# A change to a kernel

A Trainium2 kernel in raw Bass. Each change is traced through the code before it is run; then its result is given, and at the end why.

## The inputs

From the reference program:

~~~python
D_MODEL = 1024
BATCH = 1
SEQ = 256
DEPTH = 2
N_MIXERS = 2
D_PLE = 256
D_FF = 2816
RMS_EPS = 1e-6
SSD_EXPAND = 2
SSD_D_INNER = SSD_EXPAND * D_MODEL
SSD_HEAD_DIM = 64
SSD_HEADS = SSD_D_INNER // SSD_HEAD_DIM
SSD_GROUPS = 8
SSD_D_STATE = 128
SSD_CONV = 5
SSD_CHUNK = 128
SSD_BC = SSD_GROUPS * SSD_D_STATE
SSD_CONV_DIM = SSD_D_INNER + 4 * SSD_BC
SSD_IN_DIM = SSD_D_INNER + SSD_CONV_DIM + 2 * SSD_HEADS
GRID_W = 64
NA_HEAD_DIM = 64
NA_HEADS = D_MODEL // NA_HEAD_DIM
NA_WIN_ROWS = 8
NA_WIN_COLS = 16
NA_QBLOCK_COLS = 16
NA_KBLOCK_COLS = NA_QBLOCK_COLS + NA_WIN_COLS
NA_RPB_ROWS = 2 * NA_WIN_ROWS - 1
NA_RPB_COLS = 2 * NA_WIN_COLS - 1
N_SSD_LAYERS = (DEPTH + 1) // 2
N_NA_LAYERS = DEPTH // 2
DEPTH_2 = 1
HEAD_DIM = 64
N_HEADS_SB = 8
N_HEADS_FOX = 8
N_HEADS_MOBA = 8
BRANCH_WIDTH = 8 * HEAD_DIM
N_BRANCH = 3
D_FF_2 = 4 * D_MODEL
Q_BLOCK = 128
MOBA_BLOCK = 256
MOBA_TOPK = 3
MOBA_Q_CHUNK = 32
NEG_INF = -1e30
FORGET_BIAS_INIT = 2.0
def setup_inputs(seed=0):
    out = dict(first_inputs(seed))
    for name, value in second_inputs(seed + 1).items():
        if name != "x":
            out[name + "_2"] = value
    return out
def setup_inputs(seed=0):
    import zlib
    import numpy as np
    out = dict(_drawn_inputs(seed))
    spreads = {}
    factors = {'ffn1_norm': 4.668,
     'ffn2_norm': 7.13,
     'ple_norm': 27.648,
     'ple_post_norm': 21.557,
     'ssd_d': 7.285,
     'ssd_norm': 4.05,
     'na_q_norm': 24.889,
     'na_k_norm': 28.426,
     'na_rpb': 64.0,
     'norm_mix_2': 7.272,
     'norm_mlp_2': 17.704,
     'norm_final_2': 7.432,
     'b_forget_2': 2.8}
    for name, (base, spread) in spreads.items():
        noise = np.random.default_rng([zlib.crc32(name.encode()), seed]).standard_normal(out[name].shape)
        drawn = base * np.exp(spread * noise) if base else spread * noise
        out[name] = __import__('jax').numpy.asarray(drawn.astype(out[name].dtype))
    for name, factor in factors.items():
        out[name] = (out[name] * factor).astype(out[name].dtype)
    return out
~~~

## The kernel

This version passes the check below. Parts that the changes do not touch are left out, as marked.

~~~python
from contextlib import ExitStack
import numpy as np
import concourse.bass as bass
from concourse import mybir
F32 = mybir.dt.float32
F32R = mybir.dt.float32r
ALU = mybir.AluOpType
ACT = mybir.ActivationFunctionType
AX = mybir.AxisListType.X
P = 128
D = 1024
EPS = 1e-6
BIG = 1e30
NRAW, NSPL = 4, 3
TILE = 2048
C_ID, C_U, C_LO, C_SU, C_SL, C_NLO = (128 * i for i in range(6))
C_REL = 768
C_CM = C_REL + 384
C_NA = C_CM + 128
C_ONE = C_NA + 64
C_NEG = C_ONE + 1
C_HALF = C_NEG + 1
NCST = C_HALF + 2
NORMS = ["ffn1_norm", "mix_norm", "ffn2_norm", "ple_norm"]
PR_N = 0
PR_MIX2, PR_MLP2 = 64, 72
PR_SSD = 80
PR_CW = 96
PR_CB = PR_CW + 240
PR_QN = PR_CB + 48
PR_KN = PR_QN + 1
NPRM = PR_KN + 1
# ... lines 33 to 53 left out
class Queue:
    def __init__(self, name):
        self.name, self.items, self.count = name, [], 0
    def __call__(self, fn, *waits, inc=True):
        self.items.append((fn, [w for w in waits if w is not None], inc))
        if inc:
            self.count += 1
        return (self.name, self.count)
    def emit(self, eng, sems):
        met = {}
        for fn, waits, inc in self.items:
            for name, value in waits:
                if met.get(name, 0) < value:
                    eng.wait_ge(sems[name], value)
                    met[name] = value
            done = fn()
            if inc:
                done.then_inc(sems[self.name], 1)
def program(nc, dr, mem, banks, order):
    T, V, A, G = Queue("T"), Queue("V"), Queue("A"), Queue("G")
    S, AD = Queue("S"), A
    sems_used = {}
    found = []
    def mm(out, lhsT, rhs, *w, start, stop, inc=False, skip=False):
        return T(lambda: nc.tensor.matmul(out, lhsT, rhs, start=start, stop=stop, skip_group_check=skip), *w, inc=inc)
    def tr(out, in_, *w, inc=False):
        return T(lambda: nc.tensor.transpose(out, in_, ident), *w, inc=inc)
    def act(out, in_, func, *w, **kw):
        return A(lambda: nc.scalar.activation(out, in_, func, **kw), *w)
    def tt(q, out, a, b, op, *w):
        e = nc.vector if q is V else nc.gpsimd
        return q(lambda: e.tensor_tensor(out, a, b, op), *w)
    def ts(q, out, a, s1, s2, op0, op1, *w):
        e = nc.vector if q is V else nc.gpsimd
        if op1 is None:
            return q(lambda: e.tensor_scalar(out, a, s1, None, op0), *w)
        return q(lambda: e.tensor_scalar(out, a, s1, s2, op0, op1), *w)
    def stt(out, a, s, b, op0, op1, *w):
        return V(lambda: nc.vector.scalar_tensor_tensor(out, a, s, b, op0, op1), *w)
    def f(x):
        return x.bitcast(F32)
    def dma(q, name, out, in_, *w):
        e = nc.sync if q is S else nc.scalar if q is A else nc.gpsimd
        sems_used[name] = sems_used.get(name, 0) + 16
        q(lambda: e.dma_start(out, in_).then_inc(dr["sems"][name], 16), *w, inc=False)
        return (name, sems_used[name])
    cst, prm, hwb = mem["cst"], mem["prm"], mem["hwb"]
# ... lines 101 to 107 left out
    U, LO = cst[:, C_U:C_U + P], cst[:, C_LO:C_LO + P]
    SU, SL, NLO = cst[:, C_SU:C_SU + P], cst[:, C_SL:C_SL + P], cst[:, C_NLO:C_NLO + P]
    bf = [[] for _ in range(8)]
    class Rot:
        def __init__(self, *ids):
            self.ids, self.i, self.held = ids, 0, set()
        def get(self):
            b = self.ids[self.i % len(self.ids)]
            self.i += 1
            return b
        def take(self):
            b = self.get()
            while b in self.held:
                b = self.get()
            self.held.add(b)
            return b
        def give(self, b, *toks):
            bf[b] = list(toks)
            self.held.discard(b)
# ... lines 127 to 136 left out
    class Stream:
        def __init__(self):
            self.taken = self.split_n = self.dma_n = 0
            self.landed, self.hi_t, self.lo_t, self.rel = {}, {}, {}, {}
            self.pool_lo = False
        def load(self, n):
            if order is None or n >= len(order):
                return
            pieces, a, b = order[n]
            slot = mem["raw"][:, n % NRAW, 0:a * b].rearrange("p (a b) -> p a b", a=a)
            w = [self.hi_t[n - NRAW], self.lo_t[n - NRAW]] if n >= NRAW else []
            c = 0
            for src in pieces:
                wd = src.shape[2]
                tok = dma(S, f"d_w{n % NRAW}", slot[:, :, c:c + wd], src, *w)
                c += wd
            self.landed[n] = tok
        def split(self, n):
            pieces, a, b = order[n]
            raw = mem["raw"][:, n % NRAW, 0:a * b]
            hi, lo = mem["whi"][:, n % NSPL, 0:a * b], mem["wlo"][:, n % NSPL, 0:a * b]
            free = self.rel.get(n - NSPL)
            self.hi_t[n] = act(hi, raw, ACT.Identity, self.landed[n], free)
            self.lo_t[n] = tt(G if self.pool_lo else V, lo, raw, f(hi), ALU.subtract, self.hi_t[n], free)
            self.load(n + NRAW)
        def take(self, pieces, a, b, hold=False):
            n = self.taken
            self.taken += 1
            if order is None:
                found.append((pieces, a, b))
                n = 0
                v = lambda m: mem[m][:, 0, 0:a * b].rearrange("p (a b) -> p a b", a=a)
                return n, v("whi"), v("wlo"), []
            self.ahead(n + NSPL - hold)
            v = lambda m: mem[m][:, n % NSPL, 0:a * b].rearrange("p (a b) -> p a b", a=a)
            return n, v("whi"), v("wlo"), [self.hi_t[n], self.lo_t[n]]
        def ahead(self, n):
            while order is not None and self.split_n < min(n, len(order)):
                self.split(self.split_n)
                self.split_n += 1
        def done(self, n, tok):
            self.rel[n] = tok
    W = Stream()
    def wsrc(w, k0, nk, c0, nc_):
        return w[k0 * P:(k0 + nk) * P, c0:c0 + nc_].rearrange("(k p) c -> p k c", p=P)
    def featmajor(out, hi, lo, j, rhi, rlo, nk, *w):
        for k in range(nk):
            wk = list(w) if k == 0 else []
            mm(out, hi[:, k, j:j + P], rhi[:, k, :], *wk, start=k == 0, stop=False)
            mm(out, hi[:, k, j:j + P], rlo[:, k, :], start=False, stop=False)
            last = mm(out, lo[:, k, j:j + P], rhi[:, k, :], start=False, stop=k == nk - 1, inc=k == nk - 1)
        return last
    def featmajor_first(outs, hi, lo, rhi, rlo, nk, xw, *w):
        begun = set()
        for k in range(nk):
            for j, (b, out, bw) in enumerate(outs):
                wk = (list(w) if k + j == 0 else []) + (list(bw) if k == 0 else []) + ([xw[k][0]] if j == 0 else [])
                mm(out, hi[:, k, j * P:j * P + P], rhi[:, k, :], *wk, start=b not in begun, stop=False, skip=True)
                begun.add(b)
                mm(out, lo[:, k, j * P:j * P + P], rhi[:, k, :], start=False, stop=False, skip=True)
        toks = []
        for j, (b, out, bw) in enumerate(outs):
            for k in range(nk):
                t = mm(out, hi[:, k, j * P:j * P + P], rlo[:, k, :], xw[k][1], start=False, stop=k == nk - 1, inc=k == nk - 1, skip=True)
            toks.append(t)
        return toks
    def tokmajor(outs, hi, lo, xhi, xlo, k0, nk, first, final, *w, xw=None, ends=None):
        last = None
        if ends is not None:
            for t in range(2):
                a = 0
                for c, o in enumerate(outs[t]):
                    z = a + o.shape[1]
                    for k in range(nk):
# ... lines 211 to 215 left out
                        last = mm(o, xl, hi[:, k, a:z], xw[k][1] if xw else None, start=False, stop=final and e, inc=e)
                    ends[t].append(last)
                    a = z
            return last
        order_kt = [(k, t) for k in range(nk) for t in range(2)]
        for i, (k, t) in enumerate(order_kt):
# ... lines 222 to 227 left out
            if xw is not None:
                wk.append(xw[k][0])
                wl.append(xw[k][1])
            s0 = first and k == 0
            s1 = final and k == nk - 1
# ... lines 233 to 243 left out
    class Residual:
        def __init__(self):
            self.tok, self.sq = [[None] * 2 for _ in range(2)], [None] * 2
        def put(self, t, c, tok):
            self.tok[t][c] = tok
            k = slice(c * 512, (c + 1) * 512)
            self.sq[t] = act(xn[:, t, k], h[:, t, k], ACT.Square, tok, xnfree[0], scale=1.0 / 32, accum_out=ss[:, 2 * t + c:2 * t + c + 1])
            if t == 0 and c == 1:
                self.rstd(0)
        def rstd(self, t):
            if t == 0 and self.sq[0] is None:
                return self.r0
            b = ts(V, ms[:, t:t + 1], ss[:, 2 * t:2 * t + 1], ss[:, 2 * t + 1:2 * t + 2], EPS, ALU.add, ALU.add, self.sq[t])
            r = tt(G, rs[:, t:t + 1], ms[:, t:t + 1], half[:, t:t + 1], ALU.pow, b, cin)
            if t == 0:
                self.r0, self.sq[0] = r, None
            return r
    def parts(b, hi, lo, k0, gcol, *w):
        bank = banks[b]
        src = [bank[:, j * 256:j * 256 + 256] for j in range(2)]
        g, e1 = [prm[:, gcol + j:gcol + j + 1] for j in range(2)], []
        for j in range(2):
            e1.append(act(hi[:, k0 + j, :], src[j], ACT.Identity, *w, scale=g[j]))
        toks = []
        for j in range(2):
            e2 = stt(lo[:, k0 + j, :], src[j], g[j], f(hi[:, k0 + j, :]), ALU.mult, ALU.subtract, e1[1])
            toks.append([e1[j], e2])
        bf[b] = [e2]
        return toks
    def norm_T(h_tok, gcol, hT_free, bs=(4, 5, 6, 7), ahead=0):
# ... lines 274 to 285 left out
        for i, b in enumerate(bs):
            toks += parts(b, hThi, hTlo, 2 * i, gcol + 2 * i, last[b], pin, hT_free)
        xnfree[0] = last[bs[3]]
        return toks
# ... lines 290 to 296 left out
    def residual(ends, scalar, h_tok, base=4, *w):
        out = Residual()
        for t in range(2):
            for c in range(2):
                o, k = banks[base + 2 * t + c], slice(c * 512, (c + 1) * 512)
                e = stt(h[:, t, k], o, scalar[t] if isinstance(scalar, list) else scalar, h[:, t, k], ALU.mult, ALU.add,
                        ends[t][c], h_tok.tok[t][c], *w)
                bf[base + 2 * t + c] = [e]
                out.put(t, c, e)
        return out
    def ffn(h_tok, gcol, w_up, w_down, chunks, gated, after=None, ahead=0):
        xw = norm_T(h_tok, gcol, hT_free[0], (0, 1, 2, 3) if after else (4, 5, 6, 7), ahead)
        aft = after() if after else None
        rot = Rot(0, 1, 2, 3)
        act_tok = {}
        nf = w_down.shape[0]
        for c in range(chunks + 1):
            if c < chunks:
# ... lines 315 to 318 left out
                for half_ in range(2):
# ... lines 320 to 322 left out
                    for j in range(2):
                        b, q = (bs[j], half_) if gated else (bs[half_], j)
                        outs.append((b, banks[b][:, q * 256:q * 256 + 256], bf[b] if q == 0 else []))
                    if c + half_ == 0:
                        pe[0, 0], pe[0, 1] = featmajor_first(outs, hi, lo, hThi, hTlo, 8, xw, *w)
# ... lines 328 to 333 left out
                if gated:
                    for j in range(2):
# ... lines 336 to 342 left out
                        fa_free[i] = e3
                        act_tok[c].append([e2, e3])
                else:
                    for j in range(2):
# ... lines 347 to 356 left out
            if c >= 1:
                p = c - 1
                wid = 1 if gated else 2
                for q in range(wid):
                    fin_ = p == chunks - 1 and q == wid - 1
                    n, hi, lo, w = W.take([wsrc(w_down, (p * wid + q) * 2, 2, 0, D)], 2, D, fin_)
                    if gated:
                        sl = (nchunk[0] - (2 if c < chunks else 1)) % 3
                        xh, xl = aThi[:, sl, :, :], aTlo[:, sl, :, :]
                    else:
                        xh, xl = mem["a4hi"][:, p % 2, 2 * q:2 * q + 2, :], mem["a4lo"][:, p % 2, 2 * q:2 * q + 2, :]
# ... lines 368 to 370 left out
                    W.done(n, last)
                aT_free[sl if gated else ("m", p % 2)] = aT_free["last"] = last
        return residual(ends, 0.5 if gated else 1.0, h_tok), aft
    def ple_first(i, free, row_free, base):
        pT, pThi, pTlo, pp, row = (mem[x] for x in (f"pT{i}", f"pThi{i}", f"pTlo{i}", "pp", "row"))
# ... lines 376 to 384 left out
        def after():
            sp, mp, rp = st[:, 8:12], st[:, 12:14], st[:, 14:16]
            for t in range(2):
                for c in range(2):
                    o = pp[:, t, c * 512:(c + 1) * 512]
                    a = act(o, outs[t][c], ACT.Square, last, scale=1.0 / 32, accum_out=sp[:, 2 * t + c:2 * t + c + 1])
                    b = tt(V, o, outs[t][c], row[:, c * 512:(c + 1) * 512], ALU.mult, a, lr)
                    bf[base + 2 * t + c] = [b]
                m = ts(V, mp[:, t:t + 1], sp[:, 2 * t:2 * t + 1], sp[:, 2 * t + 1:2 * t + 2], EPS, ALU.add, ALU.add, a)
                r = tt(G, rp[:, t:t + 1], mp[:, t:t + 1], half[:, t:t + 1], ALU.pow, m)
            return b, r
        return after
    def ple_second(i, h_tok, first):
# ... lines 398 to 401 left out
        for c in range(2):
# ... lines 403 to 410 left out
            for t in range(2):
                o = sg[:, t, c * 512:(c + 1) * 512]
                e0 = act(o, outs[t][c], ACT.Sigmoid, ends[t][0])
                bf[4 + 2 * t + c] = [e0]
                e1 = stt(o, o, rp[:, t:t + 1], pp[:, t, c * 512:(c + 1) * 512], ALU.mult, ALU.mult, e0, *first)
                e2 = tt(V, h[:, t, c * 512:(c + 1) * 512], h[:, t, c * 512:(c + 1) * 512], o, ALU.add, e1)
                out.put(t, c, e2)
        return out
    def ssd(h_tok):
        m = mem
        xs, gate, yThi, yTlo = m["xs"], m["gate"], m["yThi"], m["yTlo"]
        w_in, w_out = dr["ssd_w_in"][0], dr["ssd_w_out"][0]
        dtb, alog, dsk = rows[:, 0:64], rows[:, 64:128], rows[:, 128:160]
# ... lines 424 to 428 left out
        for c in range(4):
# ... lines 430 to 436 left out
            for t in range(2):
                e = act(gate[:, 2 * c:2 * c + 2, t, :], banks[b2[t]][:, :].rearrange("p (g c) -> p g c", g=2), ACT.Silu, last)
                bf[b2[t]] = [e]
                gtok[2 * c] = gtok[2 * c + 1] = e
        A(lambda: nc.scalar.preload_act_table_set("natural_log_exp_and_others"), inc=False)
        n, hi, lo, w = W.take([wsrc(w_in, 0, 8, 8192, 64)], 8, 64)
        b2 = [rot.get(), rot.get()]
        last = tokmajor([[banks[b][:, 0:64]] for b in b2], hi, lo, hThi, hTlo, 0, 8, True, True, *w, *bf[b2[0]], *bf[b2[1]])
        W.done(n, last)
        for t in range(2):
            e = tt(V, dta[:, t, :], banks[b2[t]][:, 0:64], dtb, ALU.add, last, rin)
            bf[b2[t]] = [e]
        e = act(dtmp, dta, ACT.Abs, e)
        e = act(dtmp, dtmp, ACT.Exp, e, scale=-1.0)
        ea = act(aexp, alog, ACT.Exp, rin)
        e = act(dtmp, dtmp, ACT.Ln, e, cin, bias=one)
        edt = stt(dt, dta, 0.0, dtmp, ALU.max, ALU.add, e)
        e = edta = stt(dta, dt, -1.0, aexp.unsqueeze(1).to_broadcast([P, 2, 64]), ALU.mult, ALU.mult, edt, ea)
        b = rot.get()
        o = banks[b]
        mm(o[:, 0:32], U, dta[:, 0, 0:32], e, *bf[b], start=True, stop=True)
        mm(o[:, 32:64], LO, dta[:, 0, 32:64], start=True, stop=True)
        mm(o[:, 64:96], U, dta[:, 1, 0:32], start=True, stop=True)
        mm(o[:, 96:128], LO, dta[:, 1, 32:64], start=True, stop=True)
        mm(o[:, 128:160], SL, dta[:, 0, 0:32], start=True, stop=True)
        pe = mm(o[:, 160:192], SU, dta[:, 1, 32:64], start=True, stop=True, inc=True)
        ecum = V(lambda: nc.vector.tensor_copy(cumk, o[:, 0:128].rearrange("p (t c) -> p t c", t=2)), pe)
        e1 = act(dkd, o[:, 128:192], ACT.Exp, ecum)
        e2 = act(eoff[:, 0:32], o[:, 32:64], ACT.Exp, pe)
        eeo = act(eoff[:, 32:64], o[:, 64:96], ACT.Exp, pe)
        bf[b] = [eeo]
        e = tt(V, dtd[:, 0:32], dt[:, 0, 0:32], dkd[:, 0:32], ALU.mult, e1)
        edtd = tt(V, dtd[:, 32:64], dt[:, 1, 32:64], dkd[:, 32:64], ALU.mult, e1)
        b = rot.get()
        for u, (t, d) in enumerate((t, d) for t in range(2) for d in range(2)):
            pe = mm(banks[b][0:32, u * P:u * P + P], dta[:, t, 32 * d:32 * d + 32], (U, LO)[d], *(bf[b] if u == 0 else []),
                    start=True, stop=True, inc=u == 3)
        e = act(m["ct"][0:32, :], banks[b][0:32, :], ACT.Identity, pe)
        bf[b] = [e]
        ecs = dma(A, "d_cs", dr["cum"].rearrange("u h q -> h u q"), m["ct"][0:32, :].rearrange("h (u q) -> h u q", u=4), e)
        ehw = ts(V, hwb[:, :], prm[:, PR_CW:PR_CW + 288], 0.5, None, ALU.mult, None, pin)
        cv, th = m["cv"], m["th"]
        cv_free, th_free = {}, {}
        def conv(b, blks, slots, pe_tok, scaled):
            src = [banks[b][:, j * 256:j * 256 + 256] for j in range(2)]
            if scaled:
                wt = lambda blk, j: hwb[:, blk * 5 + j:blk * 5 + j + 1]
                bt = lambda blk: hwb[:, 240 + blk:241 + blk]
            else:
                wt = lambda blk, j: prm[:, PR_CW + blk * 5 + j:PR_CW + blk * 5 + j + 1]
                bt = lambda blk: prm[:, PR_CB + blk:PR_CB + blk + 1]
            for j in range(2):
                i = slots[j]
                e = act(cv[:, i, :], src[j], ACT.Identity, pe_tok, ehw, pin, cv_free.get(i), scale=wt(blks[j], 2), bias=bt(blks[j]))
            ev = [e, e]
            for k in (0, 1, 3, 4):
                for j in range(2):
                    o, d = cv[:, slots[j], :], k - 2
                    lo_, hi_ = max(0, -d), 256 - max(0, d)
                    ev[j] = stt(o[:, lo_:hi_], src[j][:, lo_ + d:hi_ + d], wt(blks[j], k), o[:, lo_:hi_], ALU.mult, ALU.add, ev[j])
            bf[b] = [ev[1]]
            return ev
        prot, trot = Rot(0, 1), Rot(2, 3)
        xtok = {}
        def x_rows(g, es):
            b, sl = trot.get(), [(2 * g) % 4, (2 * g + 1) % 4]
            for j in range(2):
                for t in range(2):
                    pe = tr(banks[b][:, t * 256 + j * P:t * 256 + j * P + P], cv[:, sl[j], t * P:(t + 1) * P],
                            es[j], *(bf[b] if j + t == 0 else []), inc=j + t == 2)
            cv_free[sl[0]] = cv_free[sl[1]] = pe
            e = act(xs[:, g, :, :].rearrange("p t c -> p (t c)"), banks[b][:, :], ACT.Identity, pe)
            bf[b] = [e]
            xtok[g] = e
        late, convd = [], []
        def x_silu():
            if convd:
                g, sl, ev = convd.pop()
                late.append((g, [act(cv[:, sl[j], :], cv[:, sl[j], :], ACT.Silu, ev[j]) for j in range(2)]))
        for g in range(8):
            n, hi, lo, w = W.take([wsrc(w_in, 0, 8, 2048 + g * 256, 256)], 8, 256)
            b = prot.get()
            for j in range(2):
                pe = featmajor(banks[b][:, j * 256:j * 256 + 256], hi, lo, j * P, hThi, hTlo, 8, *w, *(bf[b] if j == 0 else []))
            W.done(n, pe)
            x_silu()
            if len(late) == 2:
                x_rows(*late.pop(0))
            sl = [(2 * g) % 4, (2 * g + 1) % 4]
            convd.append((g, sl, conv(b, [2 * g, 2 * g + 1], sl, pe, False)))
        bc, xd, xdd, E, Wt, cbm, cbo = m["bc"], m["xd"], m["xdd"], m["E"], m["Wt"], m["cbm"], m["cbo"]
        yt, yt2, sqj = m["yt"], m["yt2"], m["row"][:, :].rearrange("p (g t c) -> p g t c", g=2, t=2)
        ssy = st[:, 16:32]
        rot3 = Rot(2, 3, 5)
        free, ytok, bctok, xdtok, sktok = {}, {}, {}, {}, {}
        etok, cbtok, wtok, ygtok, cumtok = {}, {}, {}, {}, {}
        units = [(t, d) for t in range(2) for d in range(2)]
        def project(g, d):
            base = 4096 + 2048 * d
            n, hi, lo, w = W.take([wsrc(w_in, 0, 8, base + g * P, P), wsrc(w_in, 0, 8, base + 1024 + g * P, P)], 8, 256)
            b = prot.get()
            for j in range(2):
                pe = featmajor(banks[b][:, j * 256:j * 256 + 256], hi, lo, j * P, hThi, hTlo, 8, *w, *(bf[b] if j == 0 else []))
            W.done(n, pe)
            hT_free[0] = pe
            def after():
                ev = conv(b, [16 + 16 * d + g, 24 + 16 * d + g], [2 * d, 2 * d + 1], pe, True)
                for j in range(2):
                    i = 2 * d + j
                    e1 = act(th[:, i, :], cv[:, i, :], ACT.Tanh, ev[j], th_free.get(i))
                    e2 = stt(bc[:, g % 2, i, :], th[:, i, :], 1.0, cv[:, i, :], ALU.add, ALU.mult, e1, free.get(("bc", g % 2)))
                    cv_free[i] = th_free[i] = e2
                    bctok[g, d] = e2
            return after
        def scaled_x(g):
            hs = lambda x: x.rearrange("p t (h c) -> p t h c", h=4)
            for d in range(2):
                dv = dt[:, :, 32 * d + 4 * g:32 * d + 4 * g + 4].unsqueeze(3).to_broadcast([P, 2, 4, 64])
                tt(G, hs(xd[:, g % 2, d, :, :]), hs(xs[:, g, :, :]), dv, ALU.mult, xtok[g], edt, free.get(("xd", g % 2)))
                dv2 = dtd[:, 32 * d + 4 * g:32 * d + 4 * g + 4].unsqueeze(2).to_broadcast([P, 4, 64])
                e = tt(G, xdd[:, g % 2, d, :].rearrange("p (h c) -> p h c", h=4),
                       xs[:, g, d, :].rearrange("p (h c) -> p h c", h=4), dv2, ALU.mult, edtd, free.get(("xd", g % 2)))
                xdtok[g] = e
            dv = dsk[:, 4 * g:4 * g + 4].unsqueeze(1).unsqueeze(3).to_broadcast([P, 2, 4, 64])
            sktok[g] = tt(G, hs(yt[:, g % 2, :, :]), hs(xs[:, g, :, :]), dv, ALU.mult, rin, free.get(("yt", g % 2)), ygtok[g - 2][1] if g >= 2 else None)
        def fetch(g):
            cum = dr["cum"]
            src = bass.AP(cum.tensor, cum.offset + 4 * g * P, [[0, P], [32 * P, 4], [1, 4 * P]])
            cumtok[g] = dma(A, "d_cf", E[:, :, :], src, ecs, free.get("E"))
        def decays(g):
            for u, (t, d) in enumerate(units):
                for j in range(4):
                    hh = 32 * d + 4 * g + j
                    e = ts(V, E[:, u, j * P:(j + 1) * P], E[:, u, j * P:(j + 1) * P], cumk[:, t, hh:hh + 1], 0.0, ALU.subtract, ALU.min,
                           cumtok[g], ecum)
                etok[t, d] = act(E[:, u, :], E[:, u, :], ACT.Exp, e)
        def products(g):
            B = [bc[:, g % 2, 0, :], bc[:, g % 2, 2, :]]
            C = [bc[:, g % 2, 1, :], bc[:, g % 2, 3, :]]
            w0 = bf[4] + [bctok[g, 0], bctok[g, 1]]
            for d in range(2):
                for t in range(2):
                    c0 = (2 * d + t) * P
                    pe4 = mm(banks[4][:, c0:c0 + P], B[d][:, t * P:(t + 1) * P], C[d][:, t * P:(t + 1) * P],
                             *(w0 if d + t == 0 else []), start=True, stop=True, inc=d + t == 2)
            bo = rot3.get()
            mm(banks[bo][:, 0:P], B[0][:, 0:P], C[0][:, P:2 * P], *bf[bo], start=True, stop=True)
            peo = mm(banks[bo][:, P:2 * P], B[1][:, P:2 * P], C[1][:, 0:P], start=True, stop=True, inc=True)
            free["bc", g % 2] = peo
            cbtok[g] = act(cbo[:, :], banks[bo][:, 0:256], ACT.Identity, peo, free.get("cbo"))
            bf[bo] = [cbtok[g]]
            for d in range(2):
                mk = (U, LO)[d].unsqueeze(1).to_broadcast([P, 2, P])
                ecb = tt(V, cbm[:, 2 * d:2 * d + 2, :], banks[4][:, d * 256:d * 256 + 256].rearrange("p (t c) -> p t c", t=2),
                         mk, ALU.mult, pe4, free.get("cbm"))
            bf[4] = [ecb]
            for u, (t, d) in enumerate(units):
                e = tt(V, Wt[:, t, d, :].rearrange("p (h c) -> p h c", h=4), E[:, u, :].rearrange("p (h c) -> p h c", h=4),
                       cbm[:, 2 * d + t, :].unsqueeze(1).to_broadcast([P, 4, P]), ALU.mult, etok[t, d], ecb, free.get("W"))
                wtok[t, d] = free["E"] = free["cbm"] = e
        def outputs(g):
            mm(banks[7][:, 256:512], cbo[:, 0:P], xdd[:, g % 2, 0, :], cbtok[g], xdtok[g], *bf[7], start=True, stop=True)
            pe7 = mm(banks[7][:, 0:256], cbo[:, P:2 * P], xdd[:, g % 2, 1, :], start=True, stop=True, inc=True)
            free["cbo"] = pe7
            first = True
            for t, d in units:
                for j in range(4):
                    w = (bf[6] if first else []) + ([wtok[t, d]] if j == 0 else [])
                    pey = mm(banks[6][:, t * 256 + j * 64:t * 256 + j * 64 + 64], Wt[:, t, d, j * P:(j + 1) * P],
                             xd[:, g % 2, d, t, j * 64:(j + 1) * 64], *w, start=first, stop=t == 1 and d == 1 and j == 3,
                             inc=j == 3 and t + d == 2, skip=True)
                    first = False
            free["W"] = free["xd", g % 2] = pey
            y2 = yt[:, g % 2, :, :].rearrange("p t c -> p (t c)")
            z2 = yt2[:, :, :].rearrange("p t c -> p (t c)")
            ev = eoff.rearrange("p (t h) -> p t h", t=2)[:, :, 4 * g:4 * g + 4].unsqueeze(3).to_broadcast([P, 2, 4, 64])
            e2 = tt(V, yt2[:, :, :].rearrange("p t (h c) -> p t h c", h=4), banks[7][:, :].rearrange("p (t h c) -> p t h c", t=2, h=4), ev,
                    ALU.mult, pe7, eeo, ygtok[g - 1][0] if g else None)
            bf[7] = [e2]
            e1 = tt(V, y2, banks[6][:, :], y2, ALU.add, pey, sktok[g])
            bf[6] = [e1]
            e1 = tt(G, y2, y2, z2, ALU.add, e1, e2)
            e1 = tt(G, y2, y2, gate[:, g, :, :].rearrange("p t c -> p (t c)"), ALU.mult, e1, gtok[g])
            ygtok[g] = [e1]
        def columns_of(g):
            b = rot3.get() if g < 7 else 5
            for j in range(2):
                for t in range(2):
                    pe = tr(banks[b][:, j * 256 + t * P:j * 256 + t * P + P], yt[:, g % 2, t, j * P:(j + 1) * P],
                            ygtok[g][0], *(bf[b] if j + t == 0 else []), inc=j + t == 2)
            free["yt", g % 2] = pe
            for t in range(2):
                e2 = act(sqj[:, g % 2, t, :], yt[:, g % 2, t, :], ACT.Square, ygtok[g][0], ygtok[g - 2][1] if g > 1 else None, accum_out=ssy[:, 2 * g + t:2 * g + t + 1])
            ygtok[g].append(e2)
            ytok[g] = parts(b, yThi, yTlo, 2 * g, PR_SSD + 2 * g, pe, xdtok[g], sktok[g])
        fetch(0)
        W.pool_lo = True
        aft = project(0, 0)
        x_silu()
        x_rows(*late.pop(0))
        x_rows(*late.pop(0))
        aft()
        scaled_x(0)
        project(0, 1)()
        decays(0)
        for g in range(8):
            if g < 7:
                project(g + 1, 0)()
            products(g)
            if g < 7:
                aft = project(g + 1, 1)
            if g:
                columns_of(g - 1)
            if g < 7:
                fetch(g + 1)
                scaled_x(g + 1)
                aft()
            outputs(g)
            if g < 7:
                decays(g + 1)
        W.pool_lo = False
        acc0 = [[banks[2 * t + c] for c in range(2)] for t in range(2)]
        free_at = free["W"]
        for g in range(8):
            if g == 7:
                columns_of(7)
            n, hi, lo, w = W.take([wsrc(w_out, 2 * g, 2, 0, D)], 2, D, g == 7)
            fw = bf[0] + bf[1] + bf[2] + bf[3] if g == 0 else []
            ends = [[], []] if g == 7 else None
            last = tokmajor(acc0, hi, lo, yThi, yTlo, 2 * g, 2, g == 0, g == 7, *w, *fw, xw=ytok[g], ends=ends)
            W.done(n, last)
        e2 = ygtok[7][1]
        e = V(lambda: nc.vector.tensor_reduce(ss[:, 0:2], ssy.rearrange("p (g t) -> p t g", t=2), AX, ALU.add), e2)
        e = ts(V, ms, ss[:, 0:2], 1.0 / 2048, EPS, ALU.mult, ALU.add, e)
        r = tt(G, rs, ms, half, ALU.pow, e)
        first = ple_first(0, [free_at], e2, 4)
        return residual(ends, [rs[:, 0:1], rs[:, 1:2]], h_tok, 0, r), first
    def natt(h_tok, tb_tok):
        m = mem
        qn, v, qT, kT, tb, bm, sr, pt, sq = m["qn"], m["nv"], m["qT"], m["kT"], m["tb"], m["bm"], m["sr"], m["pt"], m["sq"]
        w_qkv, w_out = dr["na_w_qkv"][0], dr["na_w_out"][0]
        xw = norm_T(h_tok, PR_N + 8 * 5, hT_free[0])
        eq = ts(V, st[:, 32:33], prm[:, PR_QN:PR_QN + 1], 0.125, None, ALU.mult, None, pin)
        gains = [st[:, 32:33], prm[:, PR_KN:PR_KN + 1]]
        rot, trot = Rot(0, 1, 2, 3), Rot(4, 5, 6, 7)
        qfree, sqfree = {}, {}
        ttok = {}
        cnt = 0
        late = []
        def transposes(item):
            which, c, toks = item
            dst = (qT, kT)[which]
            for pb in range(2):
                b = trot.get()
                for j in range(2):
# ... lines 692 to 704 left out
        for c6 in range(6):
# ... lines 706 to 722 left out
            for t in range(2):
# ... lines 724 to 726 left out
                sv, mv, rv = (st[:, 40 + 32 * x + 8 * slot:48 + 32 * x + 8 * slot] for x in range(3))
                e1 = V(lambda a=sv, b=sq[:, i, :].rearrange("p (h c) -> p h c", h=8): nc.vector.tensor_reduce(a, b, AX, ALU.add), e0,
                       qfree.get(slot))
                sqfree[i] = e1
                e1 = ts(V, mv, sv, 1.0 / 64, EPS, ALU.mult, ALU.add, e1)
                e1 = tt(G, rv, mv, half[:, 0:1].to_broadcast([P, 8]), ALU.pow, e1)
                e1 = tt(V, qn[:, slot, :].rearrange("p (h c) -> p h c", h=8), banks[b2[t]][:, :].rearrange("p (h c) -> p h c", h=8),
                        rv.unsqueeze(2).to_broadcast([P, 8, 64]), ALU.mult, e1, qfree.get(slot))
                bf[b2[t]] = [e1]
                toks.append((slot, e1))
            late.append((which, c, toks))
        rot = Rot(0, 1, 2, 3, 4, 5, 6, 7)
        oThi, oTlo = hThi, hTlo
# ... lines 740 to 742 left out
        def bias(hd):
            for t in range(2):
                base = tb[:, hd, :]
                ap = list(base.ap)
                win = bass.AP(base.tensor, base.offset + 249 - (3 - 2 * t) * 31, [list(ap[0]), [-31, 4], [-1, 64]])
                bmt[hd] = tt(G, bm[:, hd % 3, t, :].rearrange("p (r c) -> p r c", r=4), win, nam, ALU.add, *tb_tok, cin,
                             free.get(("bm", hd % 3)))
        free["q"] = qfree[0]
        state = {}
        mx, nm, rsum, rinv = st[:, 136:142], st[:, 142:148], st[:, 148:154], st[:, 154:160]
        def scores(hd):
            blk, p0 = hd // 2, 64 * (hd % 2)
            b = rot.take()
            for t in range(2):
                pe = mm(banks[b][:, t * 256:t * 256 + 256], qT[p0:p0 + 64, blk, t * P:(t + 1) * P], kT[p0:p0 + 64, blk, :],
                        ttok[0, blk], ttok[1, blk], *(bf[b] if t == 0 else []), start=True, stop=True, inc=t == 1)
            state[hd] = b, pe
        def exps(hd):
            i, (b, pe) = hd % 3, state[hd]
            s = sr[:, hd % 4, :]
            e = tt(V, s, banks[b][:, :], bm[:, i, :, :].rearrange("p t c -> p (t c)"), ALU.add, pe, bmt[hd], free.get(("sr", hd % 4)))
            rot.give(b, e)
            free["bm", i] = e
            x = nm[:, 2 * i:2 * i + 2]
            e = V(lambda: nc.vector.tensor_reduce(x, s.rearrange("p (t c) -> p t c", t=2), AX, ALU.max, negate=True), e)
            for t in range(2):
                y = s[:, t * 256:t * 256 + 256]
                e1 = act(y, y, ACT.Exp, e, bias=nm[:, 2 * i + t:2 * i + t + 1], accum_out=rsum[:, 2 * i + t:2 * i + t + 1])
            state[hd] = e1
        def normalise(hd):
            i = hd % 3
            e = V(lambda: nc.vector.reciprocal(rinv[:, 2 * i:2 * i + 2], rsum[:, 2 * i:2 * i + 2]), state[hd])
            for t in range(2):
                y = sr[:, hd % 4, t * 256:t * 256 + 256]
                e2 = ts(V, y, y, rinv[:, 2 * i + t:2 * i + t + 1], None, ALU.mult, None, e)
            state[hd] = e2
        def stage2(hd):
            i, b = hd % 4, rot.take()
            for kt in range(2):
                for t in range(2):
                    pe = tr(banks[b][:, kt * 256 + t * P:kt * 256 + t * P + P], sr[:, i, t * 256 + kt * P:t * 256 + kt * P + P],
                            state[hd], *(bf[b] if kt + t == 0 else []), inc=kt + t == 2)
            free["sr", i] = pe
            e = act(pt[:, hd % 2, :], banks[b][:, :], ACT.Identity, pe, free.get(("pt", hd % 2)))
            rot.give(b, e)
            state[hd] = e
        def stage3(hd):
            p0 = 64 * (hd % 2)
            if hd % 2 == 0:
                state["o"] = rot.take()
            b = state["o"]
            for kt in range(2):
                pe = mm(banks[b][p0:p0 + 64, 0:256], v[:, kt, hd * 64:hd * 64 + 64], pt[:, hd % 2, kt * 256:kt * 256 + 256],
                        state[hd], vt, *(bf[b] if kt == 0 and hd % 2 == 0 else []), start=kt == 0, stop=kt == 1, inc=kt == 1)
            free["pt", hd % 2] = state[hd] = pe
            obank[hd] = b
        def split_o(hd):
            if hd % 2:
                k, b = hd // 2, obank[hd]
                e1 = act(oThi[:, k, :], banks[b][:, 0:256], ACT.Identity, state[hd], hT_free[0])
                e2 = tt(V, oTlo[:, k, :], banks[b][:, 0:256], f(oThi[:, k, :]), ALU.subtract, e1)
                rot.give(b, e1, e2)
                otok[k] = [e1, e2]
# ... lines 806 to 814 left out
        for k, c in ((0, 0), (0, 1), (1, 0), (1, 1)):
# ... lines 816 to 827 left out
            for t in range(2):
                e = tt(V, h[:, t, c * 512:(c + 1) * 512], banks[bs[t]], h[:, t, c * 512:(c + 1) * 512], ALU.add, ends[t][0], h_tok.tok[t][c])
                bf[bs[t]] = [e]
                out.put(t, c, e)
        return out, first
    def three(h_tok):
# ... lines 834 to 855 left out
        def v_tiles(col, br):
            b2 = [rot.get(), rot.get()]
            for k in range(2):
                n, hi, lo, w = W.take([wsrc(w_in, 4 * k, 4, col, 512)], 4, 512)
                fw = bf[b2[0]] + bf[b2[1]] if k == 0 else []
                last = tokmajor([[banks[b][:, :]] for b in b2], hi, lo, hThi, hTlo, 4 * k, 4, k == 0, k == 1, *w, *fw)
                W.done(n, last)
            for t in range(2):
                e = act(v3[:, br, t, :], banks[b2[t]][:, :], ACT.Identity, last)
                bf[b2[t]] = [e]
            vtok[br] = e
# ... lines 867 to 876 left out
        for t in range(2):
            e = tt(V, lsg[:, t, :], banks[b2[t]][:, 0:8], rows[:, 160:168], ALU.add, last, rin)
            bf[b2[t]] = [e]
        A(lambda: nc.scalar.preload_act_table_set("natural_log_exp_and_others"), inc=False)
        e = act(lt[:, :, :], lsg[:, :, :], ACT.Abs, e)
        e = act(lt[:, :, :], lt[:, :, :], ACT.Exp, e, scale=-1.0)
        e = act(lt[:, :, :], lt[:, :, :], ACT.Ln, e, bias=one)
        elsg = stt(lsg[:, :, :], lsg[:, :, :], 0.0, lt[:, :, :], ALU.min, ALU.subtract, e)
        b = rot.get()
        mm(banks[b][:, 0:8], U, lsg[:, 0, :], elsg, *bf[b], start=True, stop=True)
        mm(banks[b][:, 8:16], U, lsg[:, 1, :], start=True, stop=False)
        pe = mm(banks[b][:, 8:16], one.to_broadcast([P, P]), lsg[:, 0, :], start=False, stop=True, inc=True)
        ecq = V(lambda: nc.vector.tensor_copy(cq[:, :, :], banks[b][:, 0:16].rearrange("p (t c) -> p t c", t=2)), pe)
        bf[b] = [ecq]
        grot = Rot(0, 1)
        gtok, gstate = {}, {}
        def gate_half(i, j):
            if j == 0:
                gstate["t"] = W.take([wsrc(w_in, 0, 8, 4616 + i * 256, 256)], 8, 256)
                gstate["b"] = grot.get()
            (n, hi, lo, w), b = gstate["t"], gstate["b"]
            pe = featmajor(banks[b][:, j * 256:j * 256 + 256], hi, lo, j * P, hThi, hTlo, 8, *w, *(bf[b] if j == 0 else []))
            if j:
                W.done(n, pe)
                hT_free[0] = pe
                e = act(gts[:, 2 * i:2 * i + 2, :].rearrange("p a b -> p (a b)"), banks[b][:, :], ACT.Identity, pe)
                bf[b] = [e]
                gtok[i] = e
# ... lines 905 to 909 left out
        def two(x):
            ap = list(x.ap)
            return bass.AP(x.tensor, x.offset, [list(ap[0]), [256, 2], [1, P]])
        def qkap(which, hd, lo_, hi_):
            p0 = 64 * (hd % 2)
            return qk[p0:p0 + 64, which, hd // 2, lo_:hi_]
        def scores(br, hd, b):
            w = bf[b] + [qktok[2 * br, hd // 2], qktok[2 * br + 1, hd // 2]]
            q, k = 2 * br, 2 * br + 1
            if br == 0:
                mm(banks[b][:, 0:256], qkap(k, hd, 0, P), qkap(q, hd, 0, 256), *w, start=True, stop=True)
                return mm(banks[b][:, 256:384], qkap(k, hd, P, 256), qkap(q, hd, P, 256), start=False, stop=True, inc=True, skip=True)
            mm(banks[b][:, 0:P], qkap(q, hd, 0, P), qkap(k, hd, 0, P), *w, start=True, stop=True)
            return mm(banks[b][:, P:384], qkap(q, hd, P, 256), qkap(k, hd, 0, 256), start=True, stop=True, inc=True)
        def stage0(n):
            br, hd = n // 8, n % 8
            if br == 1:
# ... lines 927 to 930 left out
                c = ck[:, n % 2, :]
                e1 = tt(V, two(c), banks[b][:, 0:256].rearrange("p (a b) -> p a b", a=2), cm.unsqueeze(1).to_broadcast([P, 2, P]), ALU.add, pe,
                        free.get(("ck", n % 2)))
                e2 = act(c[:, P:256], banks[b][:, 0:P], ACT.Identity, e1)
# ... lines 935 to 962 left out
        def stage1b(n):
            br, i, (b, e) = n // 8, n % 3, state[n]
            s = s1[:, n % 4, :]
            if br == 0:
                e = stt(s, banks[b][:, 0:384], 0.0, s, ALU.max, ALU.add, e)
                e = tt(V, two(s), two(s), SU.unsqueeze(1).to_broadcast([P, 2, P]), ALU.mult, e)
            else:
                e = r = V(lambda: nc.vector.reciprocal(rinv[:, 2 * i:2 * i + 2], rsum[:, 2 * i:2 * i + 2]), e)
                for t, (a, z) in enumerate(segs):
                    e = ts(V, s[:, a:z], s[:, a:z], rinv[:, 2 * i + t:2 * i + t + 1], None, ALU.mult, None, r)
            state[n] = b, e
# ... lines 974 to 994 left out
        def stage2b(n):
            if n < 8:
                o = s2[:, n % 4, :]
                state[n] = tt(V, two(o), two(o), SU.unsqueeze(1).to_broadcast([P, 2, P]), ALU.mult, state[n])
        otok = {}
        def stage3(n):
            br, hd, j = n // 8, n % 8, n % 4
            p0 = 64 * (hd % 2)
            if hd % 2 == 0:
                state["o"] = arot.take()
            b = state["o"]
            mm(banks[b][p0:p0 + 64, 0:256], v3[:, br, 0, hd * 64:hd * 64 + 64], s2[:, j, 0:256], state[n], vtok[br],
               *(bf[b] if hd % 2 == 0 else []), start=True, stop=False, skip=True)
            pe = mm(banks[b][p0:p0 + 64, P:256], v3[:, br, 1, hd * 64:hd * 64 + 64], s2[:, j, 256:384], start=False, stop=True, inc=True, skip=True)
            free["s2", j] = pe
            state[n] = b, pe
        def stage4(n):
            br, hd = n // 8, n % 8
            if hd % 2:
                b, pe = state[n]
                otok[br] = act(oT[:, br * 4 + hd // 2, :], banks[b][:, 0:256], ACT.Identity, pe)
                arot.give(b, otok[br])
            if hd == 7:
                o4 = oT[:, br * 4:br * 4 + 4, :].rearrange("p a b -> p (a b)")
                hi4, lo4 = (oS[:, 2 * br + x, :, :].rearrange("p a b -> p (a b)") for x in range(2))
                e1 = act(hi4, o4, ACT.Identity, otok[br])
                ostok[br] = [e1, tt(V if br == 2 else G, lo4, o4, f(hi4), ALU.subtract, e1)]
# ... lines 1022 to 1033 left out
        def sigmoid(br):
            x = gts[:, 8 * br:8 * br + 8, :].rearrange("p a b -> p (a b)")
            sig[br] = act(x, x, ACT.Sigmoid, *[gtok[4 * br + i] for i in range(4)])
# ... lines 1037 to 1117 left out
    def put(name, shape, dt=F32, offset=None):
        size = int(np.prod(shape[1:])) * 4
        o = at[0] if offset is None else offset
        mem[name] = nc.alloc_sbuf_tensor_at(name, list(shape), dt, offset=o)
        if offset is None:
            at[0] += (size + 63) // 64 * 64
        return o + (size + 63) // 64 * 64
# ... lines 1125 to 1141 left out
    def phase(*items):
        o = z
        for name, shape, *dt in items:
            o = put(name, shape, dt[0] if dt else F32, o)
        if o > 229368:
            raise ValueError(f"{items[-1][0]} ends at {o}")
        return o
# ... lines 1149 to 1173 left out
def build(nc, dr):
    mem = layout(nc)
    with ExitStack() as ctx:
        banks = [ctx.enter_context(nc.psum_tensor(f"bank{i}", [P, 512], F32))[:, :] for i in range(8)]
        names = ["T", "V", "A", "G", "S", "d_x", "d_x1", "d_c", "d_p", "d_r", "d_pt", "d_row", "d_tb", "d_out", "d_cs", "d_cf"] + [f"d_w{i}" for i in range(NRAW)]
        sems = {n: ctx.enter_context(nc.semaphore("s_" + n)) for n in names}
# ... lines 1180 to 1184 left out
        def _(e):
            q["S"].emit(e, sems)
        @block.scalar
        def _(e):
            q["A"].emit(e, sems)
        @block.vector
        def _(e):
            q["V"].emit(e, sems)
        @block.gpsimd
        def _(e):
            q["G"].emit(e, sems)
        @block.tensor
        def _(e):
            q["T"].emit(e, sems)
WHOLE = ["x", "ffn1_w_gu", "ffn1_w_down", "ffn2_w_gu", "ffn2_w_down", "ple_w_gate", "ple_w_proj", "ple_post_norm", "ssd_w_in",
         "ssd_dt_bias", "ssd_a_log", "ssd_d", "ssd_w_out", "na_w_qkv", "na_w_out", "w_in_2", "b_forget_2", "w_branch_2",
         "w_out_2", "w_up_2", "w_down_2", "norm_final_2"]
def columns(a):
    return np.asarray(a).reshape(-1, P).T
def kernel(**inputs):
# ... lines 1205 to 1219 left out
    for name, v in arrays.items():
        ins["in_" + name] = v
        dr[name] = nc.dram_tensor("in_" + name, v.shape, F32, kind="ExternalInput").ap()
    dr["cum"] = nc.dram_tensor("cum", (4, 32, P), F32, kind="Internal").ap()
    dr["out"] = nc.dram_tensor("out_0", (1, 256, D), F32, kind="ExternalOutput").ap()
# ... lines 1225 to 1228 left out
~~~

## The check

Each version is built for the chip and then run in the instruction-level simulator with its race detector on. The run must end, and the outputs must be finite and agree with the reference within bounds. A version can fail by a data race, a semaphore race, a deadlock, NaN or inf, wrong values, a read of memory that it has not written, or a refusal by the build. The simulator fills memory that was never written with NaN and refuses most reads of bytes that still belong to an earlier tile. The race detector takes semaphore waits and drains, with what follows from them, as order. Queue order serves between TensorE's matmuls and transposes, except in the row-tile case below; on another engine it does not order a compute instruction's write after an earlier compute instruction's read, whatever the distance. It also counts as data races, when nothing orders them, two engines on one PSUM bank and 32-partition quadrant, reads included; two matmuls from different row tiles of one tiling mode into one bank and quadrant; and two Pool instructions in which different Q7 cores both read or both write the same 16 partitions, the cores being counted from each operand's start partition. A wait on an engine's compute instruction covers its earlier compute instructions. Most reads of SBUF or PSUM bytes last written under another tensor's name are refused, padding included.

## Change 1, to the kernel above

~~~diff
--- before.py
+++ after.py
@@ -488,14 +488,16 @@
             for j in range(2):
                 i = slots[j]
                 e = act(cv[:, i, :], src[j], ACT.Identity, pe_tok, ehw, pin, cv_free.get(i), scale=wt(blks[j], 2), bias=bt(blks[j]))
-            ev = [e, e]
-            for k in (0, 1, 3, 4):
-                for j in range(2):
-                    o, d = cv[:, slots[j], :], k - 2
-                    lo_, hi_ = max(0, -d), 256 - max(0, d)
-                    ev[j] = stt(o[:, lo_:hi_], src[j][:, lo_ + d:hi_ + d], wt(blks[j], k), o[:, lo_:hi_], ALU.mult, ALU.add, ev[j])
-            bf[b] = [ev[1]]
-            return ev
+            def others():
+                ev = [e, e]
+                for k in (0, 1, 3, 4):
+                    for j in range(2):
+                        o, d = cv[:, slots[j], :], k - 2
+                        lo_, hi_ = max(0, -d), 256 - max(0, d)
+                        ev[j] = stt(o[:, lo_:hi_], src[j][:, lo_ + d:hi_ + d], wt(blks[j], k), o[:, lo_:hi_], ALU.mult, ALU.add, ev[j])
+                bf[b] = [ev[1]]
+                return ev
+            return others
         prot, trot = Rot(0, 1), Rot(2, 3)
         xtok = {}
         def x_rows(g, es):
@@ -523,7 +525,7 @@
             if len(late) == 2:
                 x_rows(*late.pop(0))
             sl = [(2 * g) % 4, (2 * g + 1) % 4]
-            convd.append((g, sl, conv(b, [2 * g, 2 * g + 1], sl, pe, False)))
+            convd.append((g, sl, conv(b, [2 * g, 2 * g + 1], sl, pe, False)()))
         bc, xd, xdd, E, Wt, cbm, cbo = m["bc"], m["xd"], m["xdd"], m["E"], m["Wt"], m["cbm"], m["cbo"]
         yt, yt2, sqj = m["yt"], m["yt2"], m["row"][:, :].rearrange("p (g t c) -> p g t c", g=2, t=2)
         ssy = st[:, 16:32]
@@ -539,8 +541,9 @@
                 pe = featmajor(banks[b][:, j * 256:j * 256 + 256], hi, lo, j * P, hThi, hTlo, 8, *w, *(bf[b] if j == 0 else []))
             W.done(n, pe)
             hT_free[0] = pe
+            others = conv(b, [16 + 16 * d + g, 24 + 16 * d + g], [2 * d, 2 * d + 1], pe, True)
             def after():
-                ev = conv(b, [16 + 16 * d + g, 24 + 16 * d + g], [2 * d, 2 * d + 1], pe, True)
+                ev = others()
                 for j in range(2):
                     i = 2 * d + j
                     e1 = act(th[:, i, :], cv[:, i, :], ACT.Tanh, ev[j], th_free.get(i))
@@ -637,11 +640,13 @@
         x_rows(*late.pop(0))
         aft()
         scaled_x(0)
-        project(0, 1)()
+        aft = project(0, 1)
+        aft()
+        aft = project(1, 0)
         decays(0)
         for g in range(8):
             if g < 7:
-                project(g + 1, 0)()
+                aft()
             products(g)
             if g < 7:
                 aft = project(g + 1, 1)
@@ -652,6 +657,8 @@
                 scaled_x(g + 1)
                 aft()
             outputs(g)
+            if g < 6:
+                aft = project(g + 2, 0)
             if g < 7:
                 decays(g + 1)
         W.pool_lo = False
~~~

### Trace

1. The hunks, in order.
 - `conv`: the two `act` writes of `cv[:, slots[j], :]` stay in the call. The eight `stt` taps and `bf[b] = [ev[1]]` move into a returned closure `others`.
 - x loop: `conv(...)()`, buffers `cv` slots 0..3, banks 0 and 1.
 - `project`: `conv(...)` is called in the body, before `after` exists; `after` calls `others()`. Slots 2d and 2d+1.
 - Before the group loop: `project(0, 1)` then `aft()`, then `aft = project(1, 0)` ahead of `decays(0)`.
 - Loop top: `aft()` replaces `project(g + 1, 0)()`.
 - Loop end: `aft = project(g + 2, 0)` for g < 6, between `outputs(g)` and `decays(g + 1)`.

2. The x loop. Calling `conv(...)()` issues two acts and then eight stts. That is the former order, and `bf[b]` is set before the next use of the bank. `e` and `src` are locals of one `conv` call, so the closure binds them correctly. This hunk leaves the instruction streams of the x loop as they were.

3. State of `late`, `convd` and `cv_free` when the x loop ends.
 - g=0: `convd` is empty at `x_silu`; conv 0 goes to slots 0,1.
 - g=1: `x_silu` moves group 0 to `late`; conv 1 goes to slots 2,3.
 - g=2: `late` is [0,1], so `x_rows(0)` runs and sets `cv_free[0]` and `cv_free[1]`; conv 2 goes to slots 0,1.
 - g=6: `late` is [4,5]; `x_rows(4)` runs on slots 0,1, `cv_free[0]` is its last transpose; conv 6 writes slots 0,1.
 - g=7: `x_silu` issues the Silu of group 6 in place in slots 0,1; `late` is [5,6]; `x_rows(5)` runs; conv 7 writes slots 2,3.
 - At the end `late` is [6], `convd` is [7]. Slots 0,1 hold group 6's activated x, which nothing has transposed yet. `cv_free[0]` still names `x_rows(4)`.

4. The call `aft = project(0, 0)`. It stands before `x_silu()`, `x_rows(*late.pop(0))`, `x_rows(*late.pop(0))`. Formerly the whole conv sat in `aft()`, after both `x_rows`, so `cv_free[0]` was the transpose of group 6. Now `others = conv(b, [16, 24], [0, 1], pe, True)` runs inside `project`. Question: does its act write slots 0,1 before group 6 has been read?
 The act is `act(cv[:, i, :], src[j], ACT.Identity, pe_tok, ehw, pin, cv_free.get(i), ...)` for i = 0, 1. Its waits are the last matmul of this projection, two old tokens, and `cv_free[0]`, the token of `x_rows(4)`. None comes from the reading of group 6.

5. The reader. `x_rows(6)` uses `trot` bank 2 and issues `tr(..., cv[:, sl[j], t * P:(t + 1) * P], es[j], *(bf[b] ...))` with `sl` = [0, 1]. `es[j]` is the Silu token of group 6, an A count before the new act. `bf[2]` is the evacuation act of `x_rows(4)`, also earlier on A. So TensorE waits for nothing at or after the new act.
 On the T queue the four transposes follow the projection's matmuls directly. The act waits for the last of those matmuls, and the transposes merely stand behind it. Both become ready together: T reads `cv[:, 0, :]` while ScalarE writes it, and no wait runs either way between them. The later `cv_free[sl[0]] = cv_free[sl[1]] = pe` of `x_rows(6)` is set after the act was queued with its waits already fixed.

6. Could another wait give an order by transitivity? The act would need T's count of the `x_rows(6)` transpose; its T waits are `pe` and older. The transposes would need an A count covering the act; theirs are older. The split acts inside `W.take` come before the matmuls and write `whi` only. No chain exists in either direction. The buffers are plain named SBUF tensors with the same `cv` name, so no refusal of reading comes in ahead. The pair is unordered on every schedule.

7. Further consequence. In `aft()`, the stts of slots 0,1 wait on `ev[j]`, the token `e` of the new act, and likewise on nothing of `x_rows(6)`. They too write what the transposes read. If the act lands first, `xs[:, 6]` receives B/C columns in place of x, finite wrong values; the race is met at the access itself.

8. Slots 2,3 in `project(0, 1)`. It is now called after both `x_rows`, so `cv_free[2]` is the transpose of group 7, and the act waits for it. Closed by `cv_free[sl[0]] = cv_free[sl[1]] = pe`.

9. `project(1, 0)` before `decays(0)`. `prot` hands out bank 0, 1, 0, 1. Bank 0 needs `bf[0]` from `others()` of (0,0), run in the first `aft()`; it does hold. `cv_free[0]` is e2 of (0,0), the stt that reads `cv` last. The act waits for it. Middle trip g=3: `aft()` finishes (4,0), then (4,1) takes bank 1 and finishes, then `project(5, 0)` takes bank 0 with `bf[0]` from (4,0). Ordered.

10. The last trips. g=5 issues `project(7, 0)`; g=6 finishes it and runs (7,1); g=7 calls none. Every (g, d) projects once, and `hT_free[0]` ends at (7,1). `free.get(("bc", g % 2))` is read in `after`, at the same point as formerly. For (2,0), `after` runs at g=1 and picks up `peo` of `products(0)`; closed.

11. Is there a cycle? `project(2, 0)` puts split acts and conv acts on A ahead of the Exp of `decays(1)`. They wait for T, where `outputs(0)` stands in front; its matmuls wait for `wtok` of group 0, whose Exps are earlier on A. Split n waits for `rel[n - 3]`, a projection already queued on T. The weight order stays the order of the `take` calls. The waits all point backwards in the queues shown, so no deadlock appears.

12. Weighing. Steps 8 to 11 close. The one fault is that of steps 4 to 6: at the first `project(0, 0)` ScalarE overwrites `cv` slots 0 and 1 while TensorE transposes group 6 out of them, with `cv_free` stale by one use. The forecast is a data race on SBUF, with wrong values behind it. The fault is certain on the printed lines and does not depend on any left-out line.

Verdict before the run: it fails with a data race (chance of passing: 3 in 100).

### Result

The version failed with a data race.

~~~text
RaceCondition: Single-core race (core 0)
WRITE(cv_84) without proper synchronization with prior op READ(cv_84) which is PE instruction #2059, but this WRITE is only synchronized with PE instructions through #2058.
Prior Instruction I-8400 :  PE Matmult wait:S[s_A]>=168 out=[dt.float32@bank2_set:[[512, 128], [1, 128]]] in=[dt.float32@cst_49_set:[[1348, 128], [1, 128]], dt.float32@cv_84_set:[[1024, 128], [1, 128]]] start_tensor_calc=True stop_tensor_calc=True is_transpose=True tile_size=(128, 128) tile_position=(0, 0) 
Current Instruction I-1324 : ACT Activation wait:S[s_T]>=101 out=[dt.float32@cv_84_set:[[1024, 128], [1, 256]]] in=[dt.float32@bank0_set:[[512, 128], [1, 256]], dt.float32@hwb_51_set+256:[[288, 128], [1, 1]], dt.float32@hwb_51_set+82:[[288, 128], [1, 1]], 0] func=ActivationFunctionType.Identity  update:S[s_A]++1
~~~

## Trying a fix

Steps 4 to 6 found this fault. The WRITE is I-1324, the ACT Activation from bank0, waiting only for s_T>=101; the READ is I-8400, the PE transpose of cv into bank2, instruction #2059. The repair must queue group 6's x_rows before project(0, 0), so cv_free[0] names its transpose.

~~~diff
--- before.py
+++ after.py
@@ -635,7 +635,7 @@
         fetch(0)
         W.pool_lo = True
+        x_rows(*late.pop(0))
         aft = project(0, 0)
         x_silu()
-        x_rows(*late.pop(0))
         x_rows(*late.pop(0))
         aft()
~~~

The list late holds only group 6 before x_silu(), so the first x_rows reads slots 0 and 1 and renews cv_free before the early acts. Group 7 stays in slots 2 and 3, which project(0, 1) awaits. Bank rotation and weight order remain unchanged. Group 6's Silu is already queued, so the moved transposes add no cycle. A small risk remains in the left-out buffer layout or in a later hidden fault; the printed waits close. Chance of passing: 90 in 100.

The patched version passed the check.

The pass confirms that the order is enough; the patched version was not run on a chip. It cures the fault. "The repair must queue group 6's x_rows before project(0, 0)" is too strong: leaving `project(0, 0)` where it stood and queuing only its conv acts after group 6's `x_rows` would also do. In the patched version group 6's transposes, with their Silu wait, stand ahead of the first projection's matmuls. The early conv placements all stay.

## Why change 1 failed

The deciding rule, that a write needs a semaphore path from an earlier read on another engine, comes from the check. Before the change `aft()` ran the whole `conv` after both `x_rows` calls, so the token it looked up was fresh. A chip can meet the fault too: the Trainium skill's architecture page calls unsynced concurrent access by independent engines a real hazard. The chip outcome is not run.

The trace in hindsight. The forecast was right. Steps 3 to 5 decided it, and they hold: they followed `cv_free[0]` to the transposes of `x_rows(4)` and named the pair that the message prints. Step 7 named a second unordered pair, the taps of slots 0 and 1 against the same transposes. The patched version does not have it, because those taps wait on acts that now wait for the transposes. Step 7's remark about wrong columns in `xs[:, 6]` is not run. The doubts closed in steps 8 to 11 (slots 2 and 3, the early `project(g + 2, 0)`, the cycle) are borne out by the pass, since the patch keeps those placements. The lines that decide the fault are printed; the definition of `pin` and the layout entry of `cv`, which steps 4 and 6 take as given, are among the left-out lines.

To carry over. When a call that looks up a free-token in a Python dictionary is moved earlier in the program text, check whether a later-issued reader of the same buffer was still to update that entry; if so the captured wait does not cover that reader, and the write races with it unless another wait or an explicit drain orders the two.
